# A change to a kernel

A Trainium2 kernel in raw Bass. Each change is traced through the code before it is run; then its result is given, and at the end why.

## The inputs

From the reference program:

~~~python
D_MODEL = 1024
BATCH = 1
SEQ = 256
DEPTH = 1
CHUNK = 64
Q_BLOCK = 128
POOL_WINDOWS = (2, 4, 8, 16)
N_POOL_GROUPS = len(POOL_WINDOWS)
POOL_GROUP_DIM = D_MODEL // 8
POOL_DIM = N_POOL_GROUPS * POOL_GROUP_DIM
N_HEADS = 8
HEAD_DIM = D_MODEL // 16
V_HEAD_DIM = 2 * HEAD_DIM
QK_DIM = N_HEADS * 2 * HEAD_DIM
V_DIM = N_HEADS * V_HEAD_DIM
IN_DIM = POOL_DIM + 2 * QK_DIM + V_DIM
D_FF = 4 * D_MODEL
N_BRANCHES = 2
EPS = 1e-6
GRID_W = 64
CTX_LEN = 256
MLA_HEADS = 8
MLA_NOPE = 64
MLA_ROPE = 32
MLA_QK = MLA_NOPE + MLA_ROPE
MLA_V = 64
Q_LORA = 384
KV_LORA = 256
NA_HEADS = 8
NA_DIM = 64
NA_WIN_H = 8
NA_WIN_W = 16
MIX_WIDTH = MLA_HEADS * MLA_V + NA_HEADS * NA_DIM
Q_COLS = Q_LORA + NA_HEADS * NA_DIM
KV_COLS = KV_LORA + MLA_ROPE + 2 * NA_HEADS * NA_DIM
N_GROUPS = 4
EXPERTS_PER_GROUP = 4
N_EXPERTS = N_GROUPS * EXPERTS_PER_GROUP
TOP_K_IN_GROUP = 2
D_EXPERT = 512
ROPE_THETA = 10000.0
NORM_EPS = 1e-6
MASK_VALUE = -1e30
_drawn_inputs = setup_inputs
def setup_inputs(seed=0):
    out = dict(first_inputs(seed))
    for name, value in second_inputs(seed + 1).items():
        if name != "x":
            out[name + "_2"] = value
    return out
def setup_inputs(seed=0):
    import zlib
    import numpy as np
    out = dict(_drawn_inputs(seed))
    spreads = {}
    factors = {'b_gate': 8.0,
     'ctx_2': 3.628,
     'b_mod_2': 5.407,
     'norm_attn_g_2': 8.0,
     'norm_ffn_g_2': 8.0,
     'q_a_norm_g_2': 8.0,
     'kv_a_norm_g_2': 8.0,
     'w_uq_2': 4.327,
     'na_rel_bias_2': 8.0,
     'b_router_group_2': 8.0,
     'b_router_expert_2': 31.8,
     'final_norm_g_2': 9.056}
    for name, (base, spread) in spreads.items():
        noise = np.random.default_rng([zlib.crc32(name.encode()), seed]).standard_normal(out[name].shape)
        drawn = base * np.exp(spread * noise) if base else spread * noise
        out[name] = __import__('jax').numpy.asarray(drawn.astype(out[name].dtype))
    for name, factor in factors.items():
        out[name] = (out[name] * factor).astype(out[name].dtype)
    return out
~~~

## The kernel

This version passes the check below. Parts that the changes do not touch are left out, as marked.

~~~python
import itertools
from contextlib import ExitStack
import numpy as np
import concourse.bass as bass
from concourse import mybir
F32 = mybir.dt.float32
F32R = mybir.dt.float32r
ALU = mybir.AluOpType
ACT = mybir.ActivationFunctionType
AX = mybir.AxisListType
P = 128
S = 256
ST = S // P
D = 1024
KD = D // P
NB = 512
# ... lines 17 to 24 left out
TT = (S + CTX) // P
Q_LORA, KV_LORA, ROPE, NOPE = 384, 256, 32, 64
# ... lines 27 to 37 left out
X_AT, B_AT, C_AT, D_AT, E_AT, G_AT, T_AT, M_AT, Z_AT = 0, 2048, 4096, 6144, 8192, 10240, 14336, 16384, 17408
# ... lines 39 to 41 left out
K_COLS, K_SEL = 1664, 1792
# ... lines 43 to 92 left out
        self.name, self.n, self.c0, self.c1, self.mod, self.last = name, n, c0, c1, mod, 0
# ... lines 94 to 101 left out
        self.view, self.at, self.nk, self.toks = view, at, nk, toks
# ... lines 103 to 111 left out
SHARING = {
    "turned": (("hT", 4), ("q", 4), ("k", 4), ("yaT", 4), ("mT", 4), ("h2", 4), ("hid", 16), ("hxT", 4), ("nk", 4),
               ("kvT", 2), ("nq", 2), ("qlT", 2), ("q2", 4), ("mixT", 4), ("hrT", 4), ("logits", 1), ("eh", 16)),
    "hi": (("hT", 4), ("yp", 2), ("yaT", 4), ("mT", 4), ("h2", 4), ("hid", 16), ("hxT", 8), ("kvT", 2), ("qlT", 2),
           ("mixT", 4), ("hrT", 4), ("eh", 16)),
    "lo": (("hT", 4), ("yp", 2), ("yaT", 4), ("mT", 4), ("h2", 4), ("hid", 16), ("hxT", 4), ("kvT", 2), ("qlT", 2),
           ("mixT", 4), ("hrT", 4), ("eh", 16)),
    "normed": (("q", 2), ("k", 2), ("o", 4), ("ctx", 2), ("attn2", 2), ("kv", 4), ("ql", 2)),
    "scored": (("na", 16), ("ml", 16)), "peaks": (("na", 16), ("ml", 16)), "probs": (("na", 16), ("ml", 16)),
    "probT_scalar": (("na", 12), ("ml", 12)), "probT_vector": (("na", 4), ("ml", 4)), "weighed": (("na", 16), ("ml", 16)),
    "out": (("na", 2), ("ml", 2)),
    "sums": (("mix", 2), ("ffn", 2), ("ctx", 2), ("attn2", 2), ("kv", 4), ("ql", 2), ("ffn2", 2), ("final_0", 1), ("final_1", 1)),
# ... lines 124 to 131 stand in the diff
for _what, _stages in SHARING.items():
    _n = 0
    for _stage, _times in _stages:
        TURNS[_stage + "_" + _what] = ("all_" + _what, _n)
        _n += _times
class Shared:
# ... lines 138 to 149 left out
        with nc.sbuf_tensor("arena_middle", [P, D_AT - B_AT], F32) as m:
            self.middle = m
        self.middle_split = ctx.enter_context(nc.sbuf_tensor("arena_middle_split", [P, D_AT - B_AT], F32R))
        self.ps = ctx.enter_context(nc.psum_tensor("psum", [P, 8, NB], F32))
        self.B = [self.ps[:, i, :] for i in range(8)]
# ... lines 155 to 157 left out
    def sem(self, name):
        name = TURNS[name][0] if name in TURNS else name
        if name not in self.made:
            self.made[name] = self.ctx.enter_context(self.nc.semaphore(name))
        return self.made[name]
    def at(self, name, n):
        return self.sem(name), n + (TURNS[name][1] if name in TURNS else 0)
    def f(self, at, *dims):
        n = int(np.prod(dims))
        first, arena = (0, self.arena_x) if at < B_AT else (B_AT, self.middle) if at < D_AT else (D_AT, self.arena)
        return split_dims(arena[:, at - first:at - first + n], dims)
# ... lines 169 to 177 left out
    def k(self, at, *dims):
        n = int(np.prod(dims))
        return split_dims(self.K[:, at:at + n], dims)
    def stat(self, n):
        a = self.stats[:, self.stat_at:self.stat_at + n]
        self.stat_at += n
        assert self.stat_at <= 1024
        return a
# ... lines 186 to 188 left out
        self.loads, self.pieces, self.first, self.last, self.mod_load = [], [], {}, {}, {}
# ... lines 190 to 221 left out
        at = (j % N_PIECES) * PIECE
        return self.whi[:, at:at + self.pieces[j].cols]
    def lo_piece(self, j):
        at = (j % N_PIECES) * PIECE
        return self.wlo[:, at:at + self.pieces[j].cols]
    def mod_acc(self, n, which=0):
        return self.f(M_AT + NB * (which if n < 4 else n % 2), NB)
    def mod_place(self, n):
        s = n - 4
        tile = self.f(Z_AT + NB * (s // 3), NB) if s < 6 else self.k(K_MODROWS, NB)
        return tile, 32 * (s % 3)
    def place(self):
# ... lines 234 to 247 left out
        self.rs = {n[0]: n[3] for n in self.norms}
        self.rank = {n[0]: i + 1 for i, n in enumerate(self.norms)}
# ... lines 250 to 266 left out
        self.merged, self.part = f(B_AT, ST, D), f(C_AT, ST, D)
# ... lines 268 to 283 left out
        self.mixed = f(B_AT, ST, D)
# ... lines 285 to 287 left out
        self.wideT = [f(T_AT + 1024 + 512 * i, TT, P) for i in range(2)]
        self.attend_stats = {n: [self.stat(16) for _ in range(4)] for n in ("na", "ml")}
        self.qm = f(B_AT, ST, HEADS * QK)
        self.qh = self.qm.rearrange("p t (h d) -> p t h d", h=HEADS)
        self.turn_scratch = [f(at, 512) for at in (C_AT + TT * (KV_LORA + ROPE), B_AT + ST * HEADS * QK)]
        self.vm, self.k2T, self.q2T = self.w(6144, TT, NB), self.w(0, HEADS, TT * P), f(D_AT, HEADS, S)
        self.kfull = [self.w(4096 + 4 * QK * i, 4, QK) for i in range(4)]
        self.g1 = f(M_AT, D)
        turned = Halves(r, 8192, KD, S)
        self.m2T, self.m2T_by_row = turned, Halves(r, 8192, KD, S)
        self.m2T_by_row.hi = lambda k, t: turned.hi((k + 4) % KD, t)
# ... lines 299 to 305 stand in the diff
        self.br, self.lg, self.lgT = f(E_AT + 160, 20), f(E_AT + 192, ST, 20), f(E_AT + 1024, S)
        self.small_at = E_AT + 256
        small = self.small
        self.chosen, self.slot = small(ST, N_EXPERTS), small(ST, N_EXPERTS)
        self.comb_row = small(ST, N_EXPERTS, 2)
        self.comb, self.row_from_end = self.comb_row[:, :, :, 0], self.comb_row[:, :, :, 1]
        self.router_softmax = [(small(ST, 4), small(ST, 4)) for _ in range(2)]
        self.most, self.most_int = small(1), small(1).bitcast(mybir.dt.int32)
        self.row_ends, self.falling = self.stat(2 * ST), self.stat(4)
# ... lines 315 to 348 left out
def hi_splitter(act, g):
    state = {"next": 0}
    def hi_to(end):
        for j in range(state["next"], min(end, len(g.pieces))):
            pc = g.pieces[j]
            if j >= N_PIECES:
                act.wait_ge(*g.at("piece_used", j - N_PIECES + 1))
            if j == 0 or g.pieces[j - 1].load != pc.load:
                act.wait_ge(*g.at(f"raw_{pc.load % N_RAW}", 16 * (pc.load // N_RAW + 1)))
            act.activation(g.hi_piece(j), g.raw_piece(j), ACT.Copy).then_inc(g.sem("hi_ready"), 1)
        state["next"] = max(state["next"], min(end, len(g.pieces)))
    return hi_to
def lo_splitter(dve, g):
    state = {"next": 0}
    def lo_to(end):
        for j in range(state["next"], min(end, len(g.pieces))):
            dve.wait_ge(*g.at("hi_ready", j + 1))
            dve.tensor_tensor(g.lo_piece(j), g.raw_piece(j), g.hi_piece(j).bitcast(F32),
                              ALU.subtract).then_inc(g.sem("lo_ready"), 1)
        state["next"] = max(state["next"], min(end, len(g.pieces)))
    return lo_to
def with_hooks(gen, hooks):
    for i, _ in enumerate(gen):
        if i in hooks:
            hooks[i]()
def gemm(pe, g, name, n, lhs, tiles, out, first=True, last=True, ready=None, release=True, k0=0, by_tile=False):
    kt = max(k for j in range(g.first[name, n], g.last[name, n] + 1) for k, _, _, _ in g.pieces[j].blocks) + 1
    for i, j in enumerate(range(g.first[name, n], g.last[name, n] + 1)):
        hi, lo = g.hi_piece(j), g.lo_piece(j)
        if ready:
            pe.wait_ge(*g.at(ready[0], ready[1] + i))
        pe.wait_ge(*g.at("lo_ready", j + 1))
        for t in tiles:
            for k, c, at, w in g.pieces[j].blocks:
                o, ah, al = out(t, c), lhs.hi(k, t), lhs.lo(k, t)
                pe.matmul(o, ah, hi[:, at:at + w], start=first and k == k0, stop=False)
                pe.matmul(o, ah, lo[:, at:at + w], start=False, stop=False)
                m = pe.matmul(o, al, hi[:, at:at + w], start=False, stop=last and k == kt - 1)
            if release and t == tiles[-1]:
                m.then_inc(g.sem("piece_used"), 1)
            if by_tile:
                yield
        if not by_tile:
            yield
def gemm_tile(pe, g, name, n, lhs, t, c, out, done=None):
    js = range(g.first[name, n], g.last[name, n] + 1)
    pe.wait_ge(*g.at("lo_ready", js[-1] + 1))
    for j in js:
        hi, lo = g.hi_piece(j), g.lo_piece(j)
        for k, cc, at, w in g.pieces[j].blocks:
# ... lines 399 to 403 left out
        if done is None:
            m.then_inc(g.sem("piece_used"), 1)
    if done is not None:
        m.then_inc(g.sem(done), 1)
# ... lines 408 to 418 left out
    for q, which in steps:
# ... lines 420 to 434 left out
        for which in range(2):
# ... lines 436 to 438 left out
def mod_features_out(dve, g, n, out):
    dve.wait_ge(*g.at("mod_read", n + 1))
    bias = g.k(K_COLS + COL0["b_mod"] + 4 * n, 4).unsqueeze(2).to_broadcast([P, 4, 2])
    dve.tensor_tensor(g.mod_f[:, 4 * n:4 * n + 4, :], out[:, 0:8].rearrange("p (k two) -> p k two", two=2), bias,
                      ALU.add).then_inc(g.sem("mod_f"), 1)
# ... lines 444 to 446 left out
def mod_row_out(act, g, n, out):
    tile, base = g.mod_place(n)
    act.wait_ge(*g.at("mod_sum", n - 3))
    act.wait_ge(*g.at("rows_zero", 3))
    act.activation(tile[base:base + 1, :], out[base:base + 1, :], ACT.Copy).then_inc(g.sem("mod_row"), 1)
def mod_spread(pe, g, n, out):
    tile, base = g.mod_place(n)
    pe.wait_ge(*g.at("sel_in", 16))
    pe.wait_ge(*g.at("mod_bias_late", 8 * 16))
    pe.wait_ge(*g.at("mod_row", n - 3))
    pe.matmul(out, g.k(K_SEL, P)[base:base + 5, :], tile[base:base + 5, :], start=True,
              stop=True).then_inc(g.sem("spread"), 1)
def turn(pe, g, name, src, nk, tiles, banks, made=0, groups=None):
    per = NB // (tiles * P)
    for n, j in enumerate(range(0, nk, per)):
        if groups and n not in groups:
            continue
        b, ks = banks[n % len(banks)], range(j, min(j + per, nk))
        if n >= len(banks):
            pe.wait_ge(*g.at(name + "_lo", made + n - len(banks) + 1))
        for k in ks:
            for t in range(tiles):
                at = (k - j) * tiles * P + t * P
                m = pe.transpose(b[:, at:at + P], src(t, k), g.ident)
        m.then_inc(g.sem(name + "_turned"), 1)
def turned_hi(act, g, name, dst, nk, tiles, banks, scale=None, made=0, groups=None):
    width, per = tiles * P, NB // (tiles * P)
    for n, j in enumerate(range(0, nk, per)):
        if groups and n not in groups:
            continue
        b, ks = banks[n % len(banks)], range(j, min(j + per, nk))
        act.wait_ge(*g.at(name + "_turned", made + n + 1))
        if scale is None:
            m = act.activation(dst.hi_span(j, len(ks)), b[:, 0:len(ks) * width], ACT.Copy)
        else:
            for k in ks:
                m = act.activation(dst.hi_span(k, 1), b[:, (k - j) * width:(k - j + 1) * width], ACT.Copy, scale=scale(k))
        m.then_inc(g.sem(name + "_hi"), 1)
def turned_lo(dve, g, name, dst, nk, tiles, banks, scale=None, made=0, groups=None):
    width, per = tiles * P, NB // (tiles * P)
    for n, j in enumerate(range(0, nk, per)):
        if groups and n not in groups:
# ... lines 489 to 500 left out
def square_sum_scalar(act, g, name, src, scratch):
    act.activation(scratch, src, ACT.Square, accum_out=g.ss[name][:, 0:1]).then_inc(g.sem(name + "_sums"), 1)
# ... lines 503 to 505 left out
def normalise(dve, g, name, src, dst, tiles=ST):
    dve.wait_ge(*g.at("roots", g.rank[name]))
    for t in range(tiles):
        dve.tensor_scalar(dst(t), src(t), g.rs[name][:, t:t + 1], None, ALU.mult).then_inc(g.sem(name + "_normed"), 1)
class Chain:
    def __init__(self, eng, sem):
        self.eng, self.sem, self.n = eng, sem, 0
    def step(self, ins):
        ins.then_inc(self.sem, 1)
        self.n += 1
    def settle(self):
        self.eng.wait_ge(self.sem, self.n)
def tensor_one(pe, g):
    s, B, f = g.sem, g.B, g.f
    two = (0, 1)
# ... lines 521 to 684 left out
def scalar_one(act, g, hi_to):
    s, B, f, d = g.sem, g.B, g.f, g.dram
    def after(name, n):
        hi_to(g.last[name, n] + N_PIECES)
# ... lines 689 to 701 left out
    act.dma_start(f(T_AT, 4, 64), d["lambda_rows"]).then_inc(s("lam_in"), 16)
    act.dma_start(g.k(K_DIST, ST, S), d["dist"]).then_inc(s("dist_in"), 16)
    act.dma_start(g.k(K_SLOPE, HEADS, P), d["slopes"]).then_inc(s("slopes_in"), 16)
    act.dma_start(g.k(K_SEL, P), d["sel"]).then_inc(s("sel_in"), 16)
# ... lines 706 to 708 left out
    act.activation(g.lam_exp, g.lam_sums, ACT.Exp).then_inc(s("lam_exp"), 1)
# ... lines 710 to 713 left out
    act.wait_ge(*g.at("piece_used", g.last["w_in", 0] + 1))
# ... lines 715 to 728 left out
    for part in range(2):
# ... lines 730 to 844 left out
def vector_one(dve, g, lo_to, chain):
    s, B, f = g.sem, g.B, g.f
    def after(name, n):
        lo_to(g.last[name, n] + N_PIECES)
# ... lines 849 to 895 left out
    for part in range(2):
# ... lines 897 to 899 left out
    for part in range(2):
# ... lines 901 to 924 left out
    def gates_out(n):
        b = 2 * (n % 2)
        dve.wait_ge(*g.at("piece_used", g.last["w_gate", n] + 1))
        dve.wait_ge(*g.at("gate_bias", 16 * (n + 1)))
        for t in range(ST):
            dve.scalar_tensor_tensor(out=g.gz[:, t, n * NB:(n + 1) * NB], in0=B[b + t], scalar=g.rs["mix"][:, t:t + 1],
                                     in1=g.gb, op0=ALU.mult, op1=ALU.add).then_inc(s("gz"), 1)
    def normalise_o(q):
        z = g.o_all[:, q // 2, (q % 2) * NB:(q % 2 + 1) * NB].rearrange("p (s c) -> p s c", s=4)
        dve.wait_ge(*g.at("roots", g.rank[f"o{q}"]))
        dve.tensor_tensor(z, z, g.rs[f"o{q}"].unsqueeze(2).to_broadcast([P, 4, P]), ALU.mult).then_inc(s("o_normed"), 1)
    for u in range(18):
        if u < 16:
# ... lines 938 to 950 left out
            dve.scalar_tensor_tensor(out=w[:, 0, 0:nk], in0=w[:, 1, 0:nk], scalar=iv[:, 1:2], in1=w[:, 0, 0:nk],
                                     op0=ALU.mult, op1=ALU.add).then_inc(s("combined"), 1)
# ... lines 953 to 956 left out
        if u >= 2 and units[u - 2][1] % 4 == 3:
            q = (u - 2) // 4
            dve.wait_ge(*g.at("o_squared", q + 1))
            dve.tensor_reduce(g.ss[f"o{q}"], g.o_sq[:, q % 2, :].rearrange("p (s c) -> p s c", s=4), AX.X,
                              ALU.add).then_inc(s("o_sums"), 1)
# ... lines 962 to 964 left out
    def branch_pool(c):
        after("w_bp", c)
        dve.wait_ge(*g.at("piece_used", g.last["w_bp", c] + 1))
# ... lines 968 to 971 left out
    def branch_attention(c):
        after("w_ba", c)
        dve.wait_ge(*g.at("piece_used", g.last["w_ba", c] + 1))
        dve.wait_ge(*g.at("merged_bp", 4))
        for t in range(ST):
            pt, mg = g.part[:, t, c * NB:(c + 1) * NB], g.merged[:, t, c * NB:(c + 1) * NB]
            dve.tensor_tensor(pt, B[2 * c + t], g.gz[:, t, D + c * NB:D + (c + 1) * NB], ALU.mult).then_inc(s("branch_out"), 1)
            dve.wait_ge(*g.at("branch_out", 2 * c + t + 1))
            dve.tensor_tensor(mg, mg, pt, ALU.add).then_inc(s("merged"), 1)
    def add_x1(c):
        after("w_out", 2 + c)
        dve.wait_ge(*g.at("piece_used", g.last["w_out", 2 + c] + 1))
        for t in range(ST):
            xx = g.x[:, t, c * NB:(c + 1) * NB]
            dve.tensor_tensor(xx, B[2 * c + t], xx, ALU.add).then_inc(s("x1_added"), 1)
# ... lines 987 to 1022 left out
        for which, scale in ((1, g.scale_c), (0, g.scale_x)):
# ... lines 1024 to 1026 left out
    def context_lo(part):
        dve.wait_ge(*g.at("hc_hi", part + 1))
        dve.tensor_tensor(g.hcT.lo_span(2 * part, 2), g.hc[:, 2 * part:2 * part + 2, :].rearrange("p a b -> p (a b)"),
                          g.hcT.hi_span(2 * part, 2).bitcast(F32), ALU.subtract).then_inc(s("hc_lo"), 1)
# ... lines 1031 to 1068 left out
    dve.wait_ge(*g.at("piece_used", g.last["w_down", 7] + 1))
    for t in range(ST):
        for c in range(2):
            xx = g.x[:, t, c * NB:(c + 1) * NB]
            dve.tensor_tensor(xx, B[2 * t + c], xx, ALU.add).then_inc(s("x2_added"), 1)
def gpsimd_roots(pool, g, name, sums, n):
    rank, ss, t, rs, over = [(i + 1,) + v[1:] for i, v in enumerate(g.norms) if v[0] == name][0]
    pool.wait_ge(*g.at(sums, n))
    pool.tensor_scalar(t, ss, 1.0 / over, EPS, ALU.mult, ALU.add).then_inc(g.sem("root_args"), 1)
    pool.wait_ge(*g.at("root_args", rank))
    pool.tensor_tensor(rs, t, g.minus_half[:, 0:ss.shape[-1]], ALU.pow).then_inc(g.sem("roots"), 1)
def gpsimd_one(pool, g):
    s, d, f = g.sem, g.dram, g.f
    def mod_bias(n, name):
        tile, base = g.mod_place(n)
        pool.dma_start(tile[base + 4:base + 5, :], d["b_mod"][n:n + 1, :]).then_inc(s(name), 16)
# ... lines 1085 to 1107 left out
    for i in range(2 * S // P):
        pool.dma_start(g.rows[i * P:(i + 1) * P, :], f(Z_AT, D)).then_inc(s("rows_cleared"), 16)
# ... lines 1110 to 1112 left out
    for dst, name in ((g.tri, "tri"), (g.iota, "iota"), (g.rope, "rope"), (g.colmask, "col_mask")):
        pool.dma_start(dst, d[name]).then_inc(s("late_in"), 16)
# ... lines 1115 to 1118 left out
    s, B = g.sem, g.B
# ... lines 1120 to 1146 left out
def attend_scalar(act, g, kind, scale, background):
    s, B = g.sem, g.B
    _, neg, sums, _ = g.attend_stats[kind]
    for u in range(18):
# ... lines 1151 to 1159 left out
        if 1 <= u <= 16 and by_scalar(u - 1):
# ... lines 1161 to 1164 left out
            act.activation(g.wideT[v % 2].rearrange("p a b -> p (a b)"), B[2 + v % 2],
                           ACT.Copy).then_inc(s(kind + "_probT_scalar"), 1)
def attend_vector(dve, g, kind, scale, col0, background, chain):
    s, B = g.sem, g.B
# ... lines 1169 to 1203 left out
def tensor_two(pe, g):
    s, B, f = g.sem, g.B, g.f
    two, every = (0, 1), tuple(range(TT))
# ... lines 1207 to 1310 left out
    def project():
        part = gemm(pe, g, "w_out2", 0, g.m2T_by_row, two, lambda t, c: B[4 + t], last=False, k0=4, by_tile=True)
        for u in range(18):
# ... lines 1314 to 1318 left out
            if u in (5, 6):
                pe.wait_ge(*g.at("mixT_lo", u - 4))
                mod_spread(pe, g, u - 1, B[u - 1])
            if u in (9, 11, 13, 15):
                pe.wait_ge(*g.at("spread_out", 2))
# ... lines 1324 to 1328 left out
    attend_tensor(pe, g, "ml", ml_scores, lambda h, kt: g.vm[:, kt, h * 64:(h + 1) * 64], project())
    def turn_latent():
        pe.wait_ge(*g.at("ml_out", 2))
        turn_mixed((2, 3))
# ... lines 1333 to 1350 stand in the diff
    m.then_inc(s("logits_done"), 1)
    pe.wait_ge(*g.at("logits_known", 1))
# ... lines 1353 to 1359 stand in the diff
    pe.wait_ge(*g.at("late_in", 80))
    for t in range(ST):
        for kt in range(ST):
            m = pe.matmul(b[:, 64 + t * 16:80 + t * 16], g.tri[:, kt, t * P:(t + 1) * P], g.chosen[:, kt, :],
# ... lines 1364 to 1369 left out
def scalar_two(act, g, hi_to):
    s, B, f = g.sem, g.B, g.f
    def after(name, n):
        hi_to(g.last[name, n] + N_PIECES)
    def done(name, n):
        after(name, n)
        act.wait_ge(*g.at("piece_used", g.last[name, n] + 1))
# ... lines 1377 to 1384 left out
    for t in range(TT):
        act.activation(g.nk[:, t, :], B[4 + t], ACT.Copy).then_inc(s("nk_moved"), 1)
# ... lines 1387 to 1390 left out
    for t in range(TT):
        act.activation(g.nv[:, t, :], B[t], ACT.Copy).then_inc(s("nv_moved"), 1)
# ... lines 1393 to 1399 left out
    for j in range(4):
        act.wait_ge(*g.at("nk_turned", j + 1))
        act.activation(g.nkT[:, j, :], B[j], ACT.Copy).then_inc(s("nkT_moved"), 1)
# ... lines 1403 to 1412 left out
    act.wait_ge(*g.at("piece_used", g.last["w_in2nq", 0] + 1))
    for t in range(ST):
        act.activation(g.nq[:, t, :], B[6 + t], ACT.Copy, scale=64 ** -0.5).then_inc(s("nq_moved"), 1)
    turned_hi(act, g, "kvT", g.kvT, 2, TT, B[0:2], scale=lambda k: g.col("kv_a_g", k))
    for j in range(0, 4, 2):
        act.wait_ge(*g.at("nq_turned", j // 2 + 1))
        act.activation(g.nqT[:, j:j + 2, :].rearrange("p a b -> p (a b)"), B[2 + j // 2],
                       ACT.Copy).then_inc(s("nqT_moved"), 1)
    turned_hi(act, g, "qlT", g.qlT, 3, ST, B[4:6], scale=lambda k: g.col("q_a_g", k))
    def latent_query(n, b):
        act.wait_ge(*(g.at("uq_done", n + 1) if n < 3 else g.at("piece_used", g.last["w_uq", 0] + 1)))
        act.activation(g.qm[:, n // 2, n % 2 * 4 * QK:(n % 2 + 1) * 4 * QK], b[:, 0:4 * QK],
                       ACT.Copy).then_inc(s("qm_moved"), 1)
    def query_turned(j, b):
        act.wait_ge(*g.at("q2_turned", j + 1))
        act.activation(g.q2T[0:QK, 2 * j:2 * j + 2, :].rearrange("p a b -> p (a b)"), b[0:QK, :],
                       ACT.Copy).then_inc(s("q2T_moved"), 1)
    def latent_key(n, b):
        src = b.rearrange("p (h d) -> p h d", h=4)
        act.wait_ge(*(g.at("ukv_done", n - n // 4 + 1) if n % 4 < 3 else g.at("piece_used", g.last["w_ukv", n // 4] + 1)))
        if n >= 4:
            act.wait_ge(*g.at("k2_turned", n - 3))
        act.activation(g.kfull[n % 4][:, :, 0:NOPE], src[:, :, 0:NOPE], ACT.Copy).then_inc(s("k_nope"), 1)
        act.activation(g.vm[:, n % 4, n // 4 * 256:(n // 4 + 1) * 256].rearrange("p (h d) -> p h d", h=4), src[:, :, NOPE:P],
                       ACT.Copy).then_inc(s("vm_out"), 1)
# ... lines 1438 to 1454 left out
    def project():
        for u in range(18):
            if u == 2:
                turned_hi(act, g, "mixT", g.m2T, KD, ST, [B[4], B[5], B[0], B[1]], groups=(0, 1))
            if u in (3, 4):
                hi_to(g.first["w_out2", 0] + u + 1)
            if u in (5, 6):
                n = u - 5
                act.wait_ge(*g.at("spread", n + 1))
                act.activation(g.g1[:, n * NB:(n + 1) * NB], B[4 + n], ACT.Copy).then_inc(s("spread_out"), 1)
            if u in (11, 15):
                hi_to(g.first["w_out2", 0] + 5 + u // 14 + 1)
            yield
    attend_scalar(act, g, "ml", float(QK) ** -0.5, project())
    hi_to(g.first["w_out2", 1] + 1 + N_PIECES)
    turned_hi(act, g, "mixT", g.m2T, KD, ST, [B[4], B[5], B[0], B[1]], groups=(2, 3))
# ... lines 1471 to 1486 stand in the diff
def vector_two(dve, g, lo_to, chain):
    s, B, f = g.sem, g.B, g.f
    def after(name, n):
        lo_to(g.last[name, n] + N_PIECES)
# ... lines 1491 to 1511 left out
    dve.wait_ge(*g.at("roots", g.rank["kv"]))
    for t in range(TT):
        z = g.kvl[:, t, 0:KV_LORA]
        dve.tensor_scalar(z, z, g.rs["kv"][:, t:t + 1], None, ALU.mult).then_inc(s("kv_normed"), 1)
# ... lines 1516 to 1569 left out
    def project():
        for u in range(18):
            if u == 2:
                turned_lo(dve, g, "mixT", g.m2T, KD, ST, [B[4], B[5], B[0], B[1]], groups=(0, 1))
            if u in (3, 4):
                lo_to(g.first["w_out2", 0] + u + 1)
            if u in (11, 15):
                lo_to(g.first["w_out2", 0] + 5 + u // 14 + 1)
            yield
# ... lines 1579 to 1629 stand in the diff
        top, eq, place, first = small(ST), small(ST, 4), small(ST), small(ST, 4)
        chain.settle()
        chain.step(dve.tensor_reduce(top, v, AX.X, ALU.max))
        chain.settle()
        for t in range(ST):
            chain.step(dve.scalar_tensor_tensor(out=eq[:, t, :], in0=v[:, t, :], scalar=top[:, t:t + 1], in1=g.falling,
                                                op0=ALU.is_equal, op1=ALU.mult))
        chain.settle()
        chain.step(dve.tensor_reduce(place, eq, AX.X, ALU.max))
        chain.settle()
        chain.step(dve.tensor_tensor(first, eq, wide(place), ALU.is_equal))
# ... lines 1641 to 1643 left out
    (diff, ex), (ediff, ee) = g.router_softmax
    gs, gw = small(ST), small(ST)
    prod, es = small(ST, 4, 4), small(ST, 4)
    gb = gsel.unsqueeze(3).to_broadcast([P, ST, 4, 4])
    dve.tensor_tensor(diff, gl, wide(gtop), ALU.subtract).then_inc(s("router_diff"), 1)
    chain.settle()
    chain.step(dve.tensor_tensor(prod, el, gb, ALU.mult))
    chain.settle()
    chain.step(dve.tensor_reduce(es, prod.rearrange("p t g e -> p t e g"), AX.X, ALU.add))
# ... lines 1653 to 1658 stand in the diff
    chain.step(dve.reciprocal(gw, gs))
    p1, f1 = peak_of(ee)
    rest = small(ST, 4)
    chain.settle()
    chain.step(dve.scalar_tensor_tensor(out=rest, in0=f1, scalar=-2.0, in1=ee, op0=ALU.mult, op1=ALU.add))
# ... lines 1664 to 1666 left out
    chain.settle()
    chain.step(dve.tensor_tensor(sel2, f1, f2, ALU.add))
# ... lines 1669 to 1671 left out
    chain.settle()
    c4, s4 = (v.rearrange("p t (g e) -> p t g e", g=4) for v in (g.comb, g.chosen))
    dve.tensor_tensor(s4, gb, sel2.unsqueeze(2).to_broadcast([P, ST, 4, 4]), ALU.mult).then_inc(s("choices_known"), 1)
    chain.step(dve.reciprocal(inv, tot))
    chain.step(dve.tensor_tensor(wi, wi, a1, ALU.add))
    chain.settle()
    chain.step(dve.tensor_tensor(wgt, inv, gw, ALU.mult))
    chain.settle()
# ... lines 1680 to 1685 stand in the diff
                                        in1=g.chosen, op0=ALU.add, op1=ALU.mult))
# ... lines 1687 to 1692 stand in the diff
    chain.step(dve.tensor_tensor(from_end[0], from_end[0], from_end[1], ALU.add))
    chain.settle()
    dve.tensor_tensor(g.row_from_end.rearrange("p t (g e) -> p t g e", g=4), gb,
                      from_end[0].unsqueeze(2).to_broadcast([P, ST, 4, 4]), ALU.mult).then_inc(s("rows_known"), 1)
    dve.wait_ge(*g.at("counted_done", 1))
# ... lines 1698 to 1707 stand in the diff
    gpsimd_roots(pool, g, "kv", "kv_sums", 4)
    gpsimd_roots(pool, g, "ql", "ql_sums", 2)
    pool.wait_ge(*g.at("late_in", 80))
    mask = g.colmask.unsqueeze(1).to_broadcast([P, 8, GRID_W])
    for h in range(HEADS):
# ... lines 1713 to 1717 left out
        pool.tensor_tensor(v, v, mask, ALU.add).then_inc(s("na_bias"), 1)
    pool.wait_ge(*g.at("ml_out", 2))
    pool.dma_start(g.gain2, d["norm_ffn_g"]).then_inc(s("gain_in"), 16)
    pool.dma_start(g.wr, d["w_router"]).then_inc(s("router_in"), 16)
    pool.dma_start(g.br, d["b_router"]).then_inc(s("router_in"), 16)
    gpsimd_roots(pool, g, "ffn2", "ffn2_sums", 2)
    pool.wait_ge(*g.at("h_ready", 4))
# ... lines 1725 to 1733 left out
def tensor_moe(pe, g, overflow):
    s, B = g.sem, g.B
    one = (0,)
    last = N_EXPERTS - 1
# ... lines 1738 to 1774 left out
    def product_out(n):
        if n < SENT:
            pe.wait_ge(*g.at("Y_hi", 2 * (n + 1)))
        else:
            pe.wait_ge(*g.at("Y_lo", 2 * (n - SENT + 1)))
# ... lines 1780 to 1790 stand in the diff
    turn_choice(0, B[4])
    turn_choice(1, B[5])
    for n in range(N_EXPERTS):
        pair, odd = n // 2 + 1, n % 2
        more = pair < N_EXPERTS // 2
# ... lines 1796 to 1838 left out
def scalar_moe(act, g, hi_to, overflow):
    s, B = g.sem, g.B
    def between(name, n, i):
        hi_to(g.first[name, n] + i + 1 + N_PIECES)
    def after(name, n):
        hi_to(g.last[name, n] + N_PIECES)
    def gathered_hi(pair, part, b):
        act.wait_ge(*g.at("gathered", 4 * pair + part + 1))
        if pair >= 2:
            act.wait_ge(*g.at("piece_used", g.last["wu", 2 * (pair - 2) + 1] + 1))
        act.activation(g.X[pair % 2].hi_span(2 * part, 2), b, ACT.Copy).then_inc(s("x_hi"), 1)
    def choice_out(n, b):
# ... lines 1851 to 1856 left out
        act.activation(g.SelT[n // 2 % 2][n % 2].rearrange("p a b -> p (a b)"), b[:, 0:S],
                       ACT.Copy).then_inc(s("choice_out"), 1)
    def hid_hi(n, b):
        turned_hi(act, g, "eh", g.ehT[n], 4, 1, [b], made=n)
    def down_hi(n):
        after("wd", n)
        act.wait_ge(*g.at("piece_used", g.last["wd", n] + 1))
        if n < SENT:
            if n >= 2:
                act.wait_ge(*g.at(f"rows_sent_{n % 2}", 16 * (n // 2)))
            for c in range(2):
                act.activation(g.sent[n % 2][:, c * NB:(c + 1) * NB], B[4 + c], ACT.Copy).then_inc(s("Y_hi"), 1)
# ... lines 1869 to 1874 left out
        for c in range(2):
            act.activation(g.Y[0][:, c * NB:(c + 1) * NB], g.product_bank(n, c), ACT.Copy).then_inc(s("Y_hi"), 1)
    hi_to(g.first["wg", 0] + N_PIECES)
    act.wait_ge(*g.at("logits_done", 1))
    for part, b in enumerate((B[4], B[5], B[0], B[1])):
# ... lines 1880 to 1882 left out
    for n in range(N_EXPERTS):
# ... lines 1884 to 1890 left out
        act.wait_ge(*g.at("piece_used", g.last["wg", n] + 1))
# ... lines 1892 to 1923 left out
def vector_moe(dve, g, lo_to, overflow):
    s, B = g.sem, g.B
    def between(name, n, i):
        lo_to(g.first[name, n] + i + 1 + N_PIECES)
    def after(name, n):
        lo_to(g.last[name, n] + N_PIECES)
    def gathered_lo(pair, part, b):
        dve.wait_ge(*g.at("x_hi", 4 * pair + part + 1))
        x = g.X[pair % 2]
        dve.tensor_tensor(x.lo_span(2 * part, 2), b, x.hi_span(2 * part, 2).bitcast(F32), ALU.subtract).then_inc(s("x_lo"), 1)
    def hid_lo(n, b):
        turned_lo(dve, g, "eh", g.ehT[n], 4, 1, [b], made=n)
    def down_lo(n):
# ... lines 1937 to 1939 left out
        for c in range(2):
            at = slice(c * NB, (c + 1) * NB)
            dve.wait_ge(*g.at("Y_hi", 2 * n + c + 1))
            dve.tensor_tensor(g.Y[1][:, at], g.product_bank(n, c), g.Y[0][:, at].bitcast(F32), ALU.subtract).then_inc(s("Y_lo"), 1)
    def sum_rows():
        dve.wait_ge(*g.at("rows_back", 16))
        for t in range(ST):
            dve.tensor_tensor(g.back[:, t, :], g.back[:, t, :], g.back[:, ST + t, :], ALU.add).then_inc(s("back_added"), 1)
    def gate_rows():
        dve.wait_ge(*g.at("spread_out", 6))
# ... lines 1950 to 1952 left out
    def add_rows():
        for t in range(ST):
            dve.wait_ge(*g.at("back_gated", t + 1))
            dve.tensor_tensor(g.x[:, t, :], g.x[:, t, :], g.back[:, t, :], ALU.add).then_inc(s("x_whole"), 1)
    lo_to(g.first["wg", 0] + N_PIECES)
    for part, b in enumerate((B[4], B[5], B[0], B[1])):
        gathered_lo(0, part, b)
    for n in range(N_EXPERTS):
# ... lines 1961 to 1978 left out
        dve.wait_ge(*g.at("piece_used", g.last["wu", n] + 1))
# ... lines 1980 to 1995 left out
    dve.wait_ge(*g.at("spread_out", 6))
    dve.wait_ge(*g.at("x_whole", 2))
    for i, (t, c) in enumerate(((0, 0), (1, 0), (0, 1), (1, 1))):
        at = slice(c * NB, (c + 1) * NB)
# ... lines 2000 to 2002 left out
        dve.tensor_tensor(g.y[:, t, at], g.y[:, t, at], g.x[:, t, at], ALU.add).then_inc(s("y_made"), 1)
    dve.wait_ge(*g.at("final_gain_in", 16))
    for t in range(ST):
        name = f"final_{t}"
        dve.wait_ge(*g.at("roots", g.rank[name]))
# ... lines 2008 to 2011 left out
    s, B = g.sem, g.B
    for n in range(N_EXPERTS):
        pe.wait_ge(*g.at("over_sel", n + 1))
        for half in range(2):
# ... lines 2016 to 2052 left out
def scalar_over(act, g):
    s, B = g.sem, g.B
    for n in range(N_EXPERTS):
        for half in range(2):
            act.wait_ge(*g.at("over_gathered", 2 * n + half + 1))
            act.activation(g.over_X[:, 4 * half:4 * half + 4, :].rearrange("p a b -> p (a b)"), B[4 + half],
                           ACT.Copy).then_inc(s("over_x"), 1)
        act.wait_ge(*g.at("over_turned", n + 1))
        act.activation(g.over_weight, B[0][:, S:S + 1], ACT.Copy)
        act.activation(g.over_selT.rearrange("p a b -> p (a b)"), B[0][:, 0:S], ACT.Copy).then_inc(s("over_choice"), 1)
# ... lines 2063 to 2065 left out
        act.activation(g.over_hidT.rearrange("p a b -> p (a b)"), B[4], ACT.Copy).then_inc(s("over_hidT"), 1)
        act.wait_ge(*g.at("over_down", n + 1))
        act.activation(g.over_Y[:, 0:NB], B[4], ACT.Copy)
        act.activation(g.over_Y[:, NB:D], B[5], ACT.Copy).then_inc(s("over_y"), 1)
    act.wait_ge(*g.at("over_spread", N_EXPERTS))
    act.nop()
def vector_over(dve, g):
    s, B = g.sem, g.B
    dve.wait_ge(*g.at("piece_used", len(g.pieces)))
    dve.wait_ge(*g.at("Y_hi", 2 * N_EXPERTS))
    dve.wait_ge(*g.at("rank_known", 1))
    dve.tensor_scalar(g.slot2, g.slot, -float(SLOTS), None, ALU.add).then_inc(s("over_begun"), 1)
# ... lines 2078 to 2132 left out
    lo_to, chain = lo_splitter(dve, g), Chain(dve, g.sem("vector_steps"))
# ... lines 2134 to 2136 left out
def gpsimd_moe(pool, g):
# ... lines 2138 to 2146 left out
    pool.wait_ge(*g.at("piece_used", g.last["wu", SENT] + 1))
# ... lines 2148 to 2166 left out
        at = (i % N_RAW) * 2 * PIECE
# ... lines 2168 to 2176 left out
def shape_constants():
# ... lines 2178 to 2182 left out
    for base in (0, 32, 64):
# ... lines 2184 to 2198 left out
    half = ROPE // 2
# ... lines 2200 to 2301 left out
~~~

## The check

Each version is built for the chip and then run in the instruction-level simulator with its race detector on. The run must end, and the outputs must be finite and agree with the reference within bounds. A version can fail by a data race, a semaphore race, a deadlock, NaN or inf, wrong values, a read of memory that it has not written, or a refusal by the build. The simulator fills memory that was never written with NaN and refuses most reads of bytes that still belong to an earlier tile.

## Change 1, to the kernel above

~~~diff
--- before.py
+++ after.py
@@ -124,8 +124,8 @@
     "moved": (("u", 2), ("v", 4), ("nk", 4), ("nv", 4), ("nkT", 4), ("nq", 2), ("nqT", 2), ("qm", 4), ("q2T", 4)),
     "scaled": (("mix", 2), ("q", 4), ("k", 4)),
     "added": (("x1", 4), ("x2", 4), ("x3", 4)),
-    "done": (("mixed", 2), ("grouped", 2), ("logits", 1), ("ranked", 1), ("counted", 1)),
-    "known": (("router", 1), ("logits", 1), ("choices", 1), ("comb", 1), ("rank", 1), ("most", 1)),
+    "done": (("mixed", 2), ("grouped", 2), ("constant", 1), ("logits", 1), ("ranked", 1), ("counted", 1)),
+    "known": (("router", 1), ("constant", 1), ("logits", 1), ("choices", 1), ("comb", 1), ("rank", 1), ("most", 1)),
 }
 SHARING["tiles_turned"] = SHARING["scored"]
 TURNS = {}
@@ -299,7 +299,8 @@
         self.m2T_by_row.lo = lambda k, t: turned.lo((k + 4) % KD, t)
         self.shift2, self.scale2, self.gain2, self.g2 = (f(G_AT + D * i, D) for i in range(4))
         self.out_part = [f(T_AT + NB * t, NB) for t in range(ST)]
-        self.h, self.h_scratch = f(B_AT, ST, D), f(C_AT, ST, D)
+        self.h, self.h_scratch, self.xs = f(D_AT, ST, D), f(C_AT, ST, D), f(B_AT, ST, D)
+        self.shiftT, self.logit0 = f(T_AT + D, KD, P), self.stat(20)
         self.H_hi, self.H_lo = r(0, ST, D), r(2048, ST, D)
         self.hrT = Halves(r, 4096, KD, S)
         self.wr, self.wr_hi, self.wr_lo = f(E_AT, KD, 20), r(12288, KD, 20), r(12448, KD, 20)
@@ -1333,18 +1334,37 @@
     with_hooks(gemm(pe, g, "w_out2", 1, g.m2T_by_row, two, lambda t, c: B[2 + t], last=False, k0=4), {0: turn_latent})
     mod_spread(pe, g, 6, B[6])
     mod_spread(pe, g, 7, B[7])
-    with_hooks(gemm(pe, g, "w_out2", 2, g.m2T_by_row, two, lambda t, c: B[4 + t], first=False, ready=("mixT_lo", 3)), {})
-    mod_spread(pe, g, 8, B[0])
-    mod_spread(pe, g, 9, B[1])
-    with_hooks(gemm(pe, g, "w_out2", 3, g.m2T_by_row, two, lambda t, c: B[2 + t], first=False), {})
+    def spread_scale():
+        pe.wait_ge(*g.at("mixT_lo", 4))
+        mod_spread(pe, g, 8, B[0])
+        mod_spread(pe, g, 9, B[1])
+    def shift_features():
+        pe.wait_ge(*g.at("spread_out", 4))
+        for n in (6, 7):
+            tile, base = g.mod_place(n)
+            for j in range(4):
+                m = pe.matmul(B[n][:, j * P:(j + 1) * P], tile[base:base + 5, j * P:(j + 1) * P],
+                              g.k(K_SEL, P)[base:base + 5, :], start=True, stop=True)
+            m.then_inc(s("shift_made"), 1)
+    def turn_rows(half):
+        pe.wait_ge(*g.at("xs_ready", 2 * half + 2))
+        turn(pe, g, "hrT", lambda t, k: g.xs[:, t, k * P:(k + 1) * P], KD, ST, B[4:8], groups=(2 * half, 2 * half + 1))
+    with_hooks(gemm(pe, g, "w_out2", 2, g.m2T_by_row, two, lambda t, c: B[4 + t], first=False, ready=("mixT_lo", 3)),
+               {0: spread_scale})
+    with_hooks(gemm(pe, g, "w_out2", 3, g.m2T_by_row, two, lambda t, c: B[2 + t], first=False, by_tile=True),
+               {0: shift_features, 2: lambda: turn_rows(0)})
+    pe.wait_ge(*g.at("router_in", 32))
+    pe.wait_ge(*g.at("spread_gain", 2))
+    pe.wait_ge(*g.at("shift_kept", 2))
+    for k in range(KD):
+        m = pe.matmul(B[0][:, 0:20], g.shiftT[:, k, :], g.wr[:, k, :], start=k == 0, stop=k == KD - 1)
+    m.then_inc(s("constant_done"), 1)
+    turn_rows(1)
+    pe.wait_ge(*g.at("router_known", 1))
     pe.wait_ge(*g.at("out2_read", 4))
-    for half in range(2):
-        pe.wait_ge(*g.at("h_ready", 2 * half + 2))
-        turn(pe, g, "hrT", lambda t, k: g.h[:, t, k * P:(k + 1) * P], KD, ST, B[4:8], groups=(2 * half, 2 * half + 1))
-    pe.wait_ge(*g.at("hrT_lo", 4))
-    pe.wait_ge(*g.at("router_known", 1))
     b = B[3]
     for k in range(KD):
+        pe.wait_ge(*g.at("hrT_lo", k // 2 + 1))
         pe.matmul(b[0:20, 0:S], g.wr_hi[:, k, :], g.hrT.hi_span(k, 1), start=k == 0, stop=False)
         pe.matmul(b[0:20, 0:S], g.wr_lo[:, k, :], g.hrT.hi_span(k, 1), start=False, stop=False)
         m = pe.matmul(b[0:20, 0:S], g.wr_hi[:, k, :], g.hrT.lo_span(k, 1), start=False, stop=k == KD - 1)
@@ -1353,7 +1373,7 @@
     for t in range(ST):
         m = pe.transpose(b[:, t * 32:t * 32 + 20], g.lgT[0:20, t * P:(t + 1) * P], g.ident[0:20, 0:20])
     m.then_inc(s("logits_turned"), 1)
-    pe.wait_ge(*g.at("spread_gain", 2))
+    pe.wait_ge(*g.at("constant_known", 1))
     mod_spread(pe, g, 10, B[0])
     mod_spread(pe, g, 11, B[1])
     pe.wait_ge(*g.at("choices_known", 1))
@@ -1471,16 +1491,28 @@
     for n in (6, 7):
         act.wait_ge(*g.at("spread", n - 3))
         act.activation(g.shift2[:, (n - 6) * NB:(n - 5) * NB], B[n], ACT.Copy).then_inc(s("spread_out"), 1)
+    after("w_out2", 2)
+    for n in range(2):
+        act.wait_ge(*g.at("shift_made", n + 1))
+        act.activation(g.shiftT[:, 4 * n:4 * n + 4, :].rearrange("p a b -> p (a b)"), B[6 + n], ACT.Copy).then_inc(s("shift_kept"), 1)
     after("w_out2", 3)
+    turned_hi(act, g, "hrT", g.hrT, KD, ST, B[4:8], groups=(0, 1))
     for t in range(ST):
         act.wait_ge(*g.at("x3_added", 3 + t))
         act.activation(g.h_scratch[:, t, :], g.x[:, t, :], ACT.Square,
                        accum_out=g.ss["ffn2"][:, t:t + 1]).then_inc(s("ffn2_sums"), 1)
-    turned_hi(act, g, "hrT", g.hrT, KD, ST, B[4:8])
+    turned_hi(act, g, "hrT", g.hrT, KD, ST, B[4:8], groups=(2, 3))
+    act.wait_ge(*g.at("piece_used", g.last["w_out2", 3] + 1))
+    for i, (c, t) in enumerate(((0, 0), (0, 1), (1, 0))):
+        act.wait_ge(*g.at("h_ready", i + 1))
+        act.activation(g.H_hi[:, t, c * NB:(c + 1) * NB], g.h[:, t, c * NB:(c + 1) * NB], ACT.Copy).then_inc(s("H_hi"), 1)
+def scalar_router(act, g):
+    s, B = g.sem, g.B
+    for i, (src, dst) in enumerate(g.router_softmax):
+        act.wait_ge(*g.at("router_diff", i + 1))
+        act.activation(dst, src, ACT.Exp).then_inc(g.sem("router_exp"), 1)
     act.wait_ge(*g.at("h_ready", 4))
-    act.wait_ge(*g.at("piece_used", g.last["w_out2", 3] + 1))
-    for t in range(ST):
-        act.activation(g.H_hi[:, t, :], g.h[:, t, :], ACT.Copy).then_inc(s("H_hi"), 1)
+    act.activation(g.H_hi[:, 1, NB:D], g.h[:, 1, NB:D], ACT.Copy).then_inc(s("H_hi"), 1)
     for n in (10, 11):
         act.wait_ge(*g.at("spread", n - 3))
         act.activation(g.g2[:, (n - 10) * NB:(n - 9) * NB], B[n - 10], ACT.Copy).then_inc(s("spread_out"), 1)
@@ -1579,51 +1611,61 @@
     attend_vector(dve, g, "ml", float(QK) ** -0.5, 0, project(), chain)
     lo_to(g.first["w_out2", 1] + 1 + N_PIECES)
     turned_lo(dve, g, "mixT", g.m2T, KD, ST, [B[4], B[5], B[0], B[1]], groups=(2, 3))
-    for n in range(2):
-        after("w_out2", 2 + n)
-        b = 4 if n == 0 else 2
-        dve.wait_ge(*g.at("piece_used", g.last["w_out2", 2 + n] + 1))
+    after("w_out2", 2)
+    dve.wait_ge(*g.at("gain_in", 16))
+    for q in (8, 9):
+        dve.wait_ge(*g.at("spread", q - 3))
+        dve.scalar_tensor_tensor(out=g.scale2[:, (q - 8) * NB:(q - 7) * NB], in0=B[q - 8], scalar=1.0,
+                                 in1=g.gain2[:, (q - 8) * NB:(q - 7) * NB], op0=ALU.add,
+                                 op1=ALU.mult).then_inc(s("spread_gain"), 1)
+    dve.wait_ge(*g.at("router_in", 32))
+    chain.step(dve.tensor_copy(g.wr_hi, g.wr))
+    chain.settle()
+    dve.tensor_tensor(g.wr_lo, g.wr, g.wr_hi.bitcast(F32), ALU.subtract).then_inc(s("router_known"), 1)
+    def add_out(n, t):
+        at = slice(n * NB, (n + 1) * NB)
         dve.wait_ge(*g.at("spread_out", 2))
-        for t in range(ST):
-            xx = g.x[:, t, n * NB:(n + 1) * NB]
-            if n == 1:
-                dve.wait_ge(*g.at("x3_added", t + 1))
-            dve.tensor_tensor(g.out_part[t], B[b + t], g.g1[:, n * NB:(n + 1) * NB], ALU.mult).then_inc(s("out2_read"), 1)
-            dve.wait_ge(*g.at("out2_read", 2 * n + t + 1))
-            dve.tensor_tensor(xx, xx, g.out_part[t], ALU.add).then_inc(s("x3_added"), 1)
-        if n == 0:
-            dve.wait_ge(*g.at("gain_in", 16))
-            for q in (8, 9):
-                dve.wait_ge(*g.at("spread", q - 3))
-                dve.scalar_tensor_tensor(out=g.scale2[:, (q - 8) * NB:(q - 7) * NB], in0=B[q - 8], scalar=1.0,
-                                         in1=g.gain2[:, (q - 8) * NB:(q - 7) * NB], op0=ALU.add,
-                                         op1=ALU.mult).then_inc(s("spread_gain"), 1)
-            dve.wait_ge(*g.at("router_in", 32))
-            chain.step(dve.tensor_copy(g.wr_hi, g.wr))
-            chain.settle()
-            dve.tensor_tensor(g.wr_lo, g.wr, g.wr_hi.bitcast(F32), ALU.subtract).then_inc(s("router_known"), 1)
-        for t in range(ST):
-            at = slice(n * NB, (n + 1) * NB)
-            dve.wait_ge(*g.at("spread_gain", n + 1))
-            dve.wait_ge(*g.at("x3_added", 2 * n + t + 1))
-            chain.step(dve.tensor_tensor(g.h[:, t, at], g.x[:, t, at], g.scale2[:, at], ALU.mult))
-    chain.settle()
-    dve.wait_ge(*g.at("roots", g.rank["ffn2"]))
-    dve.wait_ge(*g.at("spread_out", 4))
-    for c in range(2):
-        for t in range(ST):
-            h = g.h[:, t, c * NB:(c + 1) * NB]
-            dve.scalar_tensor_tensor(out=h, in0=h, scalar=g.rs["ffn2"][:, t:t + 1], in1=g.shift2[:, c * NB:(c + 1) * NB],
-                                     op0=ALU.mult, op1=ALU.add).then_inc(s("h_ready"), 1)
+        if n == 1:
+            dve.wait_ge(*g.at("x3_added", t + 1))
+        dve.tensor_tensor(g.out_part[t], B[(2 if n else 4) + t], g.g1[:, at], ALU.mult).then_inc(s("out2_read"), 1)
+        dve.wait_ge(*g.at("out2_read", 2 * n + t + 1))
+        dve.tensor_tensor(g.x[:, t, at], g.x[:, t, at], g.out_part[t], ALU.add).then_inc(s("x3_added"), 1)
+        dve.wait_ge(*g.at("spread_gain", n + 1))
+        dve.wait_ge(*g.at("x3_added", 2 * n + t + 1))
+        dve.tensor_tensor(g.xs[:, t, at], g.x[:, t, at], g.scale2[:, at], ALU.mult).then_inc(s("xs_ready"), 1)
+    def over_root(c, t):
+        at = slice(c * NB, (c + 1) * NB)
+        dve.wait_ge(*g.at("xs_ready", 4))
+        dve.wait_ge(*g.at("roots", g.rank["ffn2"]))
+        dve.wait_ge(*g.at("spread_out", 4))
+        dve.scalar_tensor_tensor(out=g.h[:, t, at], in0=g.xs[:, t, at], scalar=g.rs["ffn2"][:, t:t + 1], in1=g.shift2[:, at],
+                                 op0=ALU.mult, op1=ALU.add).then_inc(s("h_ready"), 1)
+    def rows_lo(i):
+        c, t = divmod(i, 2)
+        at = slice(c * NB, (c + 1) * NB)
+        dve.wait_ge(*g.at("H_hi", i + 1))
+        dve.tensor_tensor(g.H_lo[:, t, at], g.h[:, t, at], g.H_hi[:, t, at].bitcast(F32), ALU.subtract).then_inc(s("H_lo"), 1)
+    dve.wait_ge(*g.at("piece_used", g.last["w_out2", 2] + 1))
+    add_out(0, 0)
+    add_out(0, 1)
+    after("w_out2", 3)
+    dve.wait_ge(*g.at("hrT_turned", 1))
+    add_out(1, 0)
+    dve.wait_ge(*g.at("piece_used", g.last["w_out2", 3] + 1))
+    add_out(1, 1)
     turned_lo(dve, g, "hrT", g.hrT, KD, ST, B[4:8])
-    for t in range(ST):
-        dve.wait_ge(*g.at("H_hi", t + 1))
-        dve.tensor_tensor(g.H_lo[:, t, :], g.h[:, t, :], g.H_hi[:, t, :].bitcast(F32), ALU.subtract).then_inc(s("H_lo"), 1)
+    over_root(0, 0)
+    over_root(0, 1)
+    dve.wait_ge(*g.at("constant_done", 1))
+    dve.tensor_tensor(g.logit0, B[0][:, 0:20], g.br, ALU.add).then_inc(s("constant_known"), 1)
     dve.wait_ge(*g.at("logits_done", 1))
     dve.tensor_copy(g.lgT[0:20, :], B[3][0:20, 0:S]).then_inc(s("logits_known"), 1)
+    over_root(1, 0)
     dve.wait_ge(*g.at("logits_turned", 1))
-    chain.step(dve.tensor_tensor(g.lg, B[3][:, 0:64].rearrange("p (t c) -> p t c", t=ST)[:, :, 0:20],
-                                 g.br.unsqueeze(1).to_broadcast([P, ST, 20]), ALU.add))
+    dve.wait_ge(*g.at("constant_known", 1))
+    for t in range(ST):
+        chain.step(dve.scalar_tensor_tensor(out=g.lg[:, t, :], in0=B[3][:, t * 32:t * 32 + 20],
+                                            scalar=g.rs["ffn2"][:, t:t + 1], in1=g.logit0, op0=ALU.mult, op1=ALU.add))
     small = g.small
     wide = lambda v: v.unsqueeze(2).to_broadcast([P, ST, 4])
     def peak_of(v):
@@ -1653,6 +1695,7 @@
     etop, _ = peak_of(es)
     chain.settle()
     dve.tensor_tensor(ediff, es, wide(etop), ALU.subtract).then_inc(s("router_diff"), 1)
+    over_root(1, 1)
     dve.wait_ge(*g.at("router_exp", 2))
     chain.step(dve.tensor_reduce(gs, ex, AX.X, ALU.add))
     chain.settle()
@@ -1680,6 +1723,8 @@
     chain.step(dve.tensor_tensor(wi, wi, wide(wgt), ALU.mult))
     chain.settle()
     dve.tensor_tensor(c4, gb, wi.unsqueeze(2).to_broadcast([P, ST, 4, 4]), ALU.mult).then_inc(s("comb_known"), 1)
+    rows_lo(0)
+    rows_lo(1)
     dve.wait_ge(*g.at("choices_known", 1))
     dve.wait_ge(*g.at("ranked_done", 1))
     chain.step(dve.scalar_tensor_tensor(out=g.slot, in0=B[3][:, 64:96].rearrange("p (t c) -> p t c", t=ST), scalar=1.0,
@@ -1687,6 +1732,8 @@
     chain.settle()
     dve.tensor_scalar(g.slot, g.slot, -1.0, None, ALU.add).then_inc(s("rank_known"), 1)
     choose(dve, g, 0)
+    rows_lo(2)
+    rows_lo(3)
     chain.step(dve.tensor_tensor(from_end[0], f1, wide(g.row_ends[:, 0:ST]), ALU.mult))
     chain.step(dve.tensor_tensor(from_end[1], f2, wide(g.row_ends[:, ST:2 * ST]), ALU.mult))
     chain.settle()
@@ -1698,10 +1745,6 @@
     chain.step(dve.tensor_reduce(g.most, B[3][:, 128:128 + N_EXPERTS], AX.X, ALU.max))
     chain.settle()
     dve.tensor_copy(g.most_int, g.most).then_inc(s("most_known"), 1)
-def scalar_router(act, g):
-    for i, (src, dst) in enumerate(g.router_softmax):
-        act.wait_ge(*g.at("router_diff", i + 1))
-        act.activation(dst, src, ACT.Exp).then_inc(g.sem("router_exp"), 1)
 def gpsimd_two(pool, g):
     s, d, f = g.sem, g.dram, g.f
     gpsimd_roots(pool, g, "attn2", "attn2_sums", 2)
@@ -1780,11 +1823,11 @@
     def down(n, hooks):
         pe.wait_ge(*g.at("eh_lo", n + 1))
         with_hooks(gemm(pe, g, "wd", n, g.ehT[n], one, lambda t, c: g.product_bank(n, c)), hooks)
-    pe.wait_ge(*g.at("H_lo", 2))
     pe.wait_ge(*g.at("comb_known", 1))
     pe.wait_ge(*g.at("hrT_lo", 4))
     pe.wait_ge(*g.at("spread_out", 6))
     for part, b in enumerate((B[4], B[5], B[0], B[1])):
+        pe.wait_ge(*g.at("H_lo", 2 * (part // 2) + 2))
         gather(0, part, b)
     pe.wait_ge(*g.at("x_lo", 2))
     pe.wait_ge(*g.at("rows_known", 1))
~~~

### Trace

1. Diff by hunk.
- SHARING: `constant` joins `done` (after `grouped`) and `known` (after `router`).
- Layout: `g.h` moves to D_AT (6144..8192), new `xs` at B_AT (2048..4096), `shiftT` at T_AT+1024..2048, `logit0` of 20 stat columns.
- tensor_two: spreads 8, 9 become a hook; `shift_features` writes B6/B7; `turn_rows` moves into w_out2 3; a constant product goes to B0; `hrT_lo` is awaited per k.
- scalar_two/scalar_router: `shift_kept`, split `turned_hi`, H_hi in four quarters, g2 copies moved.
- vector_two: scale and router halves earlier, `add_out`, `over_root`, `rows_lo`, new `lg`.
- tensor_moe: H_lo wait per part.

2. Shared counters. In all_done, PE increments constant_done ("m.then_inc(s("constant_done"), 1)") after grouped and before logits_done. In all_known, DVE issues router_known, constant_known, logits_known, then choices, comb, rank, most. Each counter has one engine and the listed order matches. ScalarE/VectorE are strict FIFO, and matmuls complete in program order, so prefixes hold.

3. How many pieces does w_out2 3 have? `ready=("mixT_lo", 3)` with `ready[1] + i` and mixT having 4 turns allows i = 0, 1. The attention hooks at u = 9, 11, 13, 15 match two pieces by two tiles. By tile, yields are 0 (piece 0, t0), 1 (piece 0, t1), 2 (piece 1, t0), 3 (piece 1, t1). Hook 2 therefore sits after B2 is final.

4. Hook spread_scale, after piece 0 of w_out2 2. B0/B1 held mixT groups 2 and 3; "mixT_lo", 4 frees both. DVE reaches that count before `after("w_out2", 2)`. That call needs at most piece_used for piece 0 of w_out2 2, which is released before the hook. DVE then waits spread 5 and 6, the values from n = 8, 9. No cycle appears here.

5. shift_features. B6/B7 were spreads 6, 7; "spread_out", 4 means ACT read both. `lhsT` is tile[base:base+5, 128 columns], `rhs` is K_SEL[base:base+5, :], so out is [128 features, 128]. This is mod_spread with its operands swapped, same start partition and dtypes. n=6 has base 64 and Z_AT; n=7 base 0 and Z_AT+512; both were complete for their earlier spreads. Four start=True writes hit one bank, but the Trainium skill's PSUM page says only bits are cleared, not data, and none of these accumulates. Open groups in B2/B3 are other banks. The values are right only if a selector row is constant across its columns; mod_spread already uses it to give every partition the row. Its definition is left out.

6. ACT copies B6 and B7 after shift_made 1, 2 to T_AT+1024..2048, ending at M_AT, so g1 is untouched; out_part is T_AT..+1024. The former holder wideT was consumed by attention matmuls, earlier in PE order than shift_made.

7. turn_rows(0): groups 0, 1 use B4, B5 and k = 0..3, columns 0..511. xs_ready 2 follows both c=0 add_outs, each of which waited out2_read 1 and 2, so B4/B5 have been read. turn_rows(1): B6, B7 after shift_kept 2, columns 512..1023 after xs_ready 4.

8. add_out counters: (0,0) gives out2_read, x3_added, xs_ready 1; (0,1) gives 2; (1,0) gives 3; (1,1) gives 4. out_part[t] reuse at n=1 waits x3_added t+1. xs waits spread_gain n+1 and x3_added 2n+t+1. For (1,0) DVE waits hrT_turned 1, a transpose issued after piece 1, t0; PE completion order makes B2 final while PE works on B3. (1,1) waits piece_used of the last piece.

9. Is there a cycle around that wait? PE at hook 2 needs xs_ready 2. DVE gives it before `after("w_out2", 3)`. That call needs hi pieces, whose ACT work needs at most the first piece of w_out2 3, released at yield 1. ACT first needs shift_made 2, from yield 0, which needs spread_out 4, already given. ACT then turns groups 0, 1, squares after x3_added 3, 4, then takes groups 2, 3. PE's turn_rows(1) needs xs_ready 4 only from DVE. The chain is acyclic.

10. Constant: B0 was last read for spread_gain; PE waits spread_gain 2, router_in 32 and shift_kept 2. Sum over 8 k gives shift times wr per token row, [128, 20]. DVE adds br after constant_done, one PSUM input only. mod_spread 10 rewrites B0 after constant_known, and B1 was free since spread_gain 2.

11. Logits: xs = x·scale2 is turned without the root. lg = B3·rs + (shift·wr + br), which equals the old expression. rs was waited through "roots" in over_root. hrT_lo k//2+1 runs 1,1,2,2,..,4,4, with two k per group; B3 was freed by out2_read 4. The transposes land at columns 0..19 and 32..51, matching `t * 32`. The lg steps are on the chain and peak_of settles first.

12. h: over_root waits xs_ready 4, so no same-engine stale read. h_ready order is (0,0),(0,1),(1,0),(1,1); ACT's list is the same, with H_hi 4 in scalar_router. DVE issues over_root(1,1) before waiting router_exp 2; ACT exps follow H_hi 3, which needs h_ready 3, issued before the router. The removed chain settle on h has no remaining reader without xs_ready.

13. rows_lo(i) waits H_hi i+1 and divmod gives the same (c,t). Gather parts 0, 1 use c=0 and wait H_lo 2; parts 2, 3 wait H_lo 4. DVE reaches 4 right after `choose(dve, g, 0)`; the body of choose is left out.

14. Lifetime at D_AT. q2T filled exactly 2048 columns there; its reads precede the w_out2 1, 2 and 3 products in PE order, and h is written after the last. E_AT items start at 8192, so none overlaps. h must now survive choose. Whether choose or the Pool lines after h_ready 4 write D_AT is left out. B_AT would be the place shared with arena_middle_split; h has been placed outside it, and xs is dead after h_ready 4 and turn_rows(1).

15. wr_hi is written earlier, at 12288 past m2T (8192..12288). hrT at 4096..8192 overlays kfull and vm, both finished with attention, and leaves m2T alone for the still running product. ffn2 scratch at C_AT does not meet xs.

16. The stat region gains 20 columns under the 1024 assertion; the total cannot be formed. The Exp sequence is unchanged in count, and scalar_router's caller is left out; the old end of scalar_two was the g2 loop, so it must follow.

17. Weighing: no printed line leaves a read unordered or a wait unmet. The riskiest access is DVE reading B2 before piece_used; `dve.wait_ge(*g.at("hrT_turned", 1))` closes it. The remaining doubt is the unseen users of D_AT and the selector. The forecast is that this version passes.

Verdict before the run: it passes the check (chance of passing: 77 in 100).

### Result

The version passed the check. It also gave the right result on a Trainium2 chip.

## Why change 1 passed

A near version failed with a data race:

~~~text
RaceCondition: Single-core race (core 0)
WRITE(arena_middle_split) without proper synchronization with prior op READ(arena_middle) which is DVE instruction #756, but this WRITE is only synchronized with DVE instructions through #755.
Prior Instruction I-4131 : DVE TensorTensor wait:S[H_hi]>=3 out=[dt.float32r@split_arena_set+2560:[[12800, 128], [1, 512]]] in=[dt.float32@arena_middle_set+512:[[4096, 128], [1, 512]], dt.float32@split_arena_set+512:[[12800, 128], [1, 512]]] op=AluOpType.subtract  update:S[H_lo]++1
[cut]
~~~

From that version to this one:

~~~diff
--- before.py
+++ after.py
@@ -300,5 +300,5 @@
         self.shift2, self.scale2, self.gain2, self.g2 = (f(G_AT + D * i, D) for i in range(4))
         self.out_part = [f(T_AT + NB * t, NB) for t in range(ST)]
-        self.h, self.h_scratch, self.xs = f(B_AT, ST, D), f(C_AT, ST, D), f(D_AT, ST, D)
+        self.h, self.h_scratch, self.xs = f(D_AT, ST, D), f(C_AT, ST, D), f(B_AT, ST, D)
         self.shiftT, self.logit0 = f(T_AT + D, KD, P), self.stat(20)
         self.H_hi, self.H_lo = r(0, ST, D), r(2048, ST, D)
~~~

The easiest place to break was the home of `g.h`. DVE now reads it late, because `rows_lo(2)` and `rows_lo(3)` follow `choose(dve, g, 0)`. PE starts gather part 0 after only `H_lo` 2, by `g.at("H_lo", 2 * (part // 2) + 2)`. The line that keeps this right is `self.h, self.h_scratch, self.xs = f(D_AT, ST, D), f(C_AT, ST, D), f(B_AT, ST, D)`.

The near version had `h` at B_AT, in `arena_middle`, whose bytes `arena_middle_split` reuses. Its message names the reader: a subtract waiting `S[H_hi]>=3`, input offset 512, output `split_arena_set+2560`. That is `rows_lo(2)`, t = 0, c = 1, with H_lo at 2048 + 512. The writer is not named. Likely it is ACT's `gathered_hi` filling `g.X[0]`, ordered through DVE #755, likely the end of `choose`, but not #756.

Now B_AT holds `xs`. Its last DVE read is `over_root(1, 1)`, issued before `rows_lo(0)`, and PE's turns of it precede the gathers. A write behind `H_lo` 2 is therefore behind every reader.

The deciding rule, from message and code: a write to reused bytes must be ordered after their last reader, not merely after an earlier instruction of the reader's engine.

The trace in hindsight. The forecast was right. Step 14 decided it: "h has been placed outside it, and xs is dead after h_ready 4 and turn_rows(1)". It did not join this to step 13's partial `H_lo` 2 wait, which is what makes a late read of `h` dangerous at B_AT. Step 17 instead ranked the B2 read first; `hrT_turned` 1 does close that one.



Steps 5 (selector rows), 13 (body of `choose`), 14 (other users of D_AT), 15 (whether `g.w` shares the arena of `r`) and 16 (stat total, caller of `scalar_router`) rested on left-out lines. The pass settles these for the simulator, and the correct chip result supports the selector values and the layout there. The near version is shown only in the simulator; no chip run of it is shown.

To carry over. When a wait for a whole counter is split into partial waits and some reads move later, list each buffer those late reads use and check that no aliased view of its bytes is rewritten by work that the partial wait releases.
